# A change to a kernel

A Trainium2 kernel in raw Bass. Each change is traced through the code before it is run; then its result is given, and at the end why.

## The inputs

From the reference program:

~~~python
D_MODEL = 1024
BATCH = 1
SEQ = 512
DEPTH = 1
GRID_W = 64
CTX_LEN = 256
DN_HEADS = 4
DN_DK = 128
DN_DV = 128
DN_QK = DN_HEADS * DN_DK
DN_WIDTH = DN_HEADS * DN_DV
DN_CONV_DIM = 2 * DN_QK + DN_WIDTH
SHORT_CONV = 7
CHUNK = 64
CF_CH = 512
CF_K = 31
D_MIX = DN_WIDTH + CF_CH
OFF_Z = DN_CONV_DIM
OFF_BA = OFF_Z + DN_WIDTH
OFF_CF = OFF_BA + 4 * DN_HEADS
D_IN = OFF_CF + 2 * CF_CH
N_EXPERTS = 64
TOP_K = 6
N_GROUPS = 8
TOPK_GROUPS = 4
D_EXPERT = 256
D_SHARED = 256
ROUTED_SCALE = 2.5
MOE_BLOCK = 128
EPS = 1e-6
DEPTH_2 = 2
N_MIXERS = 2
N_RWKV = (DEPTH_2 + N_MIXERS - 1) // N_MIXERS
N_MLA = DEPTH_2 // N_MIXERS
NORM_EPS = 1e-6
RWKV_HEAD = 64
RWKV_HEADS = D_MODEL // RWKV_HEAD
DECAY_LORA = 64
ICLR_LORA = 64
GN_EPS = 64e-5
N_DIR = 2
MLA_HEADS = 16
QK_NOPE = 64
QK_ROPE = 32
V_HEAD = 64
Q_LORA = 384
KV_LORA = 256
MLA_GATE = MLA_HEADS * V_HEAD
MLA_IN = Q_LORA + KV_LORA + QK_ROPE + MLA_GATE
ROPE_THETA = 10000.0
Q_BLOCK = 128
_drawn_inputs = setup_inputs
def setup_inputs(seed=0):
    out = dict(first_inputs(seed))
    for name, value in second_inputs(seed + 1).items():
        if name != "x":
            out[name + "_2"] = value
    return out
def setup_inputs(seed=0):
    import zlib
    import numpy as np
    out = dict(_drawn_inputs(seed))
    spreads = {}
    factors = {'ctx': 3.147,
     'c_ctx': 4.871,
     'g_mix': 3.051,
     'dn_norm_g': 3.258,
     'cf_ln_g': 3.809,
     'cf_ln_b': 4.56,
     'g_final': 2.72,
     'norm_g_2': 3.564,
     'rwkv_w1_2': 8.0,
     'rwkv_w2_2': 8.0,
     'rwkv_a0_2': 8.0,
     'rwkv_k_k_2': 3.235,
     'rwkv_k_a_2': 3.672,
     'rwkv_lnx_g_2': 7.849,
     'rwkv_lnx_b_2': 8.0,
     'mla_q_norm_g_2': 8.0,
     'mla_w_qb_2': 3.534,
     'mla_kv_norm_g_2': 8.0}
    for name, (base, spread) in spreads.items():
        noise = np.random.default_rng([zlib.crc32(name.encode()), seed]).standard_normal(out[name].shape)
        drawn = base * np.exp(spread * noise) if base else spread * noise
        out[name] = jnp.asarray(drawn.astype(out[name].dtype))
    for name, factor in factors.items():
        out[name] = (out[name] * factor).astype(out[name].dtype)
    return out
~~~

## The kernel

This version passes the check below. Parts that the changes do not touch are left out, as marked.

~~~python
from contextlib import ExitStack, contextmanager
import concourse.bass as bass
from concourse import mybir
F32 = mybir.dt.float32
ALU = mybir.AluOpType
ACT = mybir.ActivationFunctionType
AX = mybir.AxisListType
P = 128
D = 1024
KD = D // P
TC, TX = 256, 512
NT = (TC + TX) // P
JC = TC // P
JX = TX // P
TT = TC + TX
# ... lines 16 to 32 left out
def sbuf(nc, name, shape, dtype):
    USED[name] = USED.get(name, 0) + 1
    return nc.sbuf_tensor(f"{name}_{USED[name]}", shape, dtype)
def held(nc, stack, names):
    return {n: stack.enter_context(nc.semaphore("held_" + n)) for n in names.split()}
@contextmanager
def phase(nc, names, before=None, later=None):
    with ExitStack() as own:
        by_name = {n: own.enter_context(nc.semaphore(n)) for n in names.split()}
# ... lines 42 to 68 left out
MASK_NAMES = ["ident", "ones", "strF", "incF", "strB", "incB", "cumF", "cumB"]
# ... lines 70 to 73 left out
TOKEN_COL = SLOT_COL + NE
SUM_COL = TOKEN_COL + 6 * JX
CONST_COLS = SUM_COL + 2
RC = 32
FA_, FR_, FB_, FK_ = range(4)
SCAN_TILES = (tuple(range(NT)), tuple(range(JC))[::-1] + tuple(range(JC, NT))[::-1])
PAIR_COL = CONST_COLS
# ... lines 81 to 85 left out
def constants():
    import numpy as np
    t = np.arange(P)
    s_, t_ = t[:, None], t[None, :]
    out = np.zeros((P, ALL_COLS), np.float32)
# ... lines 91 to 94 left out
    put(2, s_ < t_)
    put(3, s_ <= t_)
    put(4, s_ > t_)
    put(5, s_ >= t_)
    put(6, (s_ <= t_).astype(np.float32) - (s_ < P // 2))
    put(7, (s_ >= t_).astype(np.float32) - (s_ >= P // 2))
    out[:, MIX_COL + 0] = t < P // 2
    out[:, MIX_COL + 1] = t >= P // 2
    out[:, MIX_COL + 2] = t >= P // 2
    out[:, MIX_COL + 3] = t < P // 2
# ... lines 105 to 111 stand in the diff
        out[:, at:at + 2 * HD + RC] = 1
        out[:, at + HD:at + HD + RC] = (u < s) if d == 0 else (u > s)
        at += 2 * HD + RC
        out[:, at:at + RC + HD] = 1
        out[:, at:at + RC] = (s <= u) if d == 0 else (s >= u)
    out[:, LANE_COL:FUTURE_COL] = np.triu(np.ones((RC, RC)), 1).reshape(1, -1)
    out[:, IOTA_COL:IOTA_COL + P] = np.arange(P)
    out[:, IOTA_COL + P:ALL_COLS] = np.arange(P) * SLOTS
    e = np.arange(RC + 1)[None, :]
    for d in range(2):
# ... lines 122 to 125 left out
    out[:, EYE_COL:IOTA_COL] = t[:, None] % HD == np.arange(HD)[None, :]
# ... lines 127 to 135 left out
    pos = np.arange(TX)
    inv = 1.0 / (10000.0 ** (np.arange(0, half, 2, dtype=np.float32) / half))
    ang = np.concatenate([(pos // GRID_W)[:, None] * inv, (pos % GRID_W)[:, None] * inv], -1)
    cos, sin = np.cos(ang.astype(np.float32)).T, np.sin(ang.astype(np.float32)).T
    for at in (0, 64):
        out[at:at + 32, ROPE_COL:ROPE_COL + TX] = np.concatenate([cos, cos])
        out[at:at + 32, ROPE_COL + TX:ROPE_COL + 2 * TX] = np.concatenate([-sin, sin])
        out[at + 32:at + 64, ROPE_COL:ROPE_COL + TX] = np.concatenate([-sin, sin])
    return out
def rows_of(spec):
    at, where = 0, {}
# ... lines 147 to 158 left out
WCH = 512
RING = 3
class Stream:
    NAMES = " mw0 mw1 mw2 m_bias m_part m_evac m_added m_sum m_row "
    def __init__(self, K, S, buf, items, banks, ring=None):
        self.K, self.S, self.items, self.N = K, S, items, len(items)
        self.ring = buf("mod_ring", [P, min(RING, self.N), KD, WCH]) if ring is None else ring
        self.sums = buf("mod_sums", [P, 2, WCH])
        self.row = buf("mod_row", [2, self.N * WCH])
        self.parts, self.total = banks
        self.w_in = (S["mw0"], S["mw1"], S["mw2"])
    def load_bias(self, sp):
        for c, (_, _, b, n) in enumerate(self.items):
            src = b[n * WCH:(n + 1) * WCH].rearrange("(a n) -> a n", a=1)
            sp.dma_start(self.row[0:2, c * WCH:(c + 1) * WCH], src.broadcast_to([2, WCH])).then_inc(self.S["m_bias"], 16)
    def load(self, sp, c):
        if c >= RING:
            sp.wait_ge(self.S["m_part"], c - RING + 1)
        _, w, _, n = self.items[c]
        sp.dma_start(self.ring[:, c % RING, :, :], w.rearrange("(p k) n -> p k n", k=KD)[:, :, n * WCH:(n + 1) * WCH])\
            .then_inc(self.w_in[c % RING], 16)
    def part(self, pe, c):
        pe.wait_ge(self.w_in[c % RING], 16 * (c // RING + 1))
# ... lines 182 to 190 stand in the diff
        if c >= 2:
            act.wait_ge(self.S["m_sum"], c - 1)
        act.activation(self.sums[:, c % 2, :], self.K.bank[self.parts][:, :], ACT.Copy).then_inc(self.S["m_evac"], 1)
    def add_bias_of(self, pool, c):
        pool.wait_ge(self.S["m_evac"], c + 1)
        own = self.sums[0:2, c % 2, :]
        pool.tensor_tensor(own, own, self.row[0:2, c * WCH:(c + 1) * WCH], ALU.add).then_inc(self.S["m_added"], 1)
    def add_bias(self, pool):
        pool.wait_ge(self.S["m_bias"], 16 * self.N)
        for c in range(self.N):
            self.add_bias_of(pool, c)
    def sum(self, pe, c):
# ... lines 203 to 205 left out
        pe.matmul(self.K.bank[self.total][0:2, :], self.K.const[:, SUM_COL:SUM_COL + 2], self.sums[:, c % 2, :],
# ... lines 207 to 211 left out
def columns_mm(pe, K, bank, row, offs):
    for n, off in enumerate(offs):
        for k in range(KD):
            mm = pe.matmul(bank[:, (n * KD + k) * 2:(n * KD + k) * 2 + 2], row[0:2, off + k * P:off + (k + 1) * P],
                           K.ident[0:2, 0:2], start=True, stop=True)
# ... lines 217 to 227 left out
def opening(K, I, vecs, inv):
# ... lines 229 to 247 left out
    with ExitStack() as c, phase(nc, names) as (block, S):
        buf = lambda name, shape: c.enter_context(sbuf(nc, name, shape, F32))
# ... lines 250 to 254 left out
        def _(sp):
            vectors_in(sp, I, vec, S["vec_in"])
            M.load_bias(sp)
            for n in range(RING):
                M.load(sp, n)
            sp.dma_start(K.const[:, :], I["consts"][:, 0:CONST_COLS]).then_inc(S["consts_in"], 16)
# ... lines 261 to 264 left out
            for where, rows, dst in ((WHERE_A, rows_a, ra), (WHERE_B, rows_b, rb)):
                for name, src in rows.items():
                    sp.dma_start(dst[where[name]:where[name] + src.shape[0], :], src).then_inc(S["rows_in"], 16)
                    n += 1
            M.load(sp, RING)
# ... lines 270 to 300 left out
        def _(pe):
# ... lines 302 to 309 left out
            pe.transpose(K.bank[0][:, 0:N_A], ra[:, :], K.ident[0:N_A, 0:N_A])
            pe.transpose(K.bank[2][:, 0:N_C], rc[:, :], K.ident[0:N_C, 0:N_C])
            pe.transpose(K.bank[1][:, 0:N_B], rb[:, :], K.ident[0:N_B, 0:N_B]).then_inc(S["turned"], 1)
# ... lines 313 to 333 left out
def norm_turn(K, tiles, gain, shift, known, ahead=None, room=()):
    nc = K.nc
    N, ctx = len(tiles), [n for n, j in enumerate(tiles) if j < JC]
    names = "xn_v xn_a turned evac_v evac_a"
    with ExitStack() as c, phase(nc, names) as (block, S):
        xn = list(room)[:N]
        if len(xn) < N:
            own = c.enter_context(sbuf(nc, "norm_xn", [P, N - len(xn), D], F32))
            xn += [own[:, n, :] for n in range(N - len(xn))]
        parts = [(k, 1) for k in range(KD) if ctx] + [(k, 0) for k in range(KD)]
# ... lines 344 to 346 left out
        def source(k, is_ctx):
            if is_ctx:
                return K.bank[k // 2][:, (k % 2) * TC:(k % 2 + 1) * TC], K.hT[:, k, 0:TC]
            return K.bank[x_bank(k)][:, :], K.hT[:, k, TC:TT]
# ... lines 351 to 355 left out
        def _(act):
            for n in range(1, N, 2):
                act.activation(xn[n], K.X[:, tiles[n], :], ACT.Copy, scale=known[:, n:n + 1]).then_inc(S["xn_a"], 1)
            for k, r in parts:
# ... lines 360 to 365 left out
        def _(dve):
            for n in range(0, N, 2):
                dve.tensor_scalar(xn[n], K.X[:, tiles[n], :], known[:, n:n + 1], None, ALU.mult).then_inc(S["xn_v"], 1)
            for k, r in parts:
# ... lines 370 to 375 left out
        def _(pe):
            def ready(n):
                pe.wait_ge(S["xn_a"] if n % 2 else S["xn_v"], n // 2 + 1)
            for n in ctx:
                ready(n)
                for k in range(KD):
                    at = (k % 2) * TC + n * P
                    tr = pe.transpose(K.bank[k // 2][:, at:at + P], xn[n][:, k * P:(k + 1) * P], K.ident)
                    if n == ctx[-1]:
                        tr.then_inc(S["turned"], 1)
            for k in range(KD):
                if ctx and x_bank(k) < 4:
                    pe.wait_ge(S["evac_v"] if x_bank(k) % 2 else S["evac_a"], x_bank(k) // 2 * 2 + 2)
                for q, n in enumerate(range(len(ctx), N)):
                    if k == 0:
                        ready(n)
                    tr = pe.transpose(K.bank[x_bank(k)][:, q * P:(q + 1) * P], xn[n][:, k * P:(k + 1) * P], K.ident)
                tr.then_inc(S["turned"], 1)
UC, UX = TC + 2 * (TAPS // 2), TX + 2 * (TAPS // 2)
# ... lines 395 to 397 left out
MIXER_SEMS = " ".join(f"w_in{i}" for i in range(RING))
def load_mixer(K, I, sp, W, n):
    off, cols = MIXER_LOADS[n]
    w = I["w_in"][0].rearrange("(k p) n -> p k n", p=P)
    sp.dma_start(K.wring[:, n % RING, :, 0:cols], w[:, :, off:off + cols]).then_inc(W[f"w_in{n % RING}"], 16)
def mixer_inputs(K, I, C, zT, cfa, cfs, ba, W):
    nc = K.nc
    loads = MIXER_LOADS
    names = ("pads mm_x mm_c qkv_out conv_x conv_c silu_done plain_out ba_turned ba_out "
             + "tap_c tap_x")
    NU = 3
# ... lines 409 to 415 stand in the diff
        def _(sp):
            for n in range(RING, len(loads)):
                sp.wait_ge(S["mm_x"], 4 * (n - RING + 1))
                load_mixer(K, I, sp, W, n)
        @block.tensor
        def _(pe):
            for f in range(NQKV + n_plain):
                n, m = divmod(f, 4)
                if m == 0:
                    pe.wait_ge(w_in[n % RING], 16 * (n // RING + 1))
                if f >= 4:
                    if f - 4 < NQKV:
                        pe.wait_ge(S["qkv_out"], f - 3)
                    else:
                        pe.wait_ge(S["plain_out"], f - 3 - NQKV)
                if f < NQKV:
                    for k in range(KD):
                        mm = pe.matmul(K.bank[2 * (f % 4) + 1][:, 0:TC], K.wring[:, n % RING, k, m * P:(m + 1) * P],
                                       K.hT[:, k, 0:TC], start=(k == 0), stop=(k == KD - 1))
                    mm.then_inc(S["mm_c"], 1)
                for k in range(KD):
                    mm = pe.matmul(K.bank[2 * (f % 4)][:, :], K.wring[:, n % RING, k, m * P:(m + 1) * P],
                                   K.hT[:, k, TC:TT], start=(k == 0), stop=(k == KD - 1))
                mm.then_inc(S["mm_x"], 1)
# ... lines 440 to 453 stand in the diff
            for a, b in ((0, PAD), (PAD + TC, UC), (UC, UC + PAD), (UC + PAD + TX, UC + UX)):
                pool.memset(U[:, :, a:b], 0.0).then_inc(S["pads"], 1)
        @block.scalar
        def _(act):
            def silu(f):
                act.wait_ge(S["conv_c"], f + 1)
                act.wait_ge(S["conv_x"], f + 1)
                act.activation(C[:, f, :], C[:, f, :], ACT.Silu).then_inc(S["silu_done"], 1)
            for f in range(NQKV):
                if f >= NU:
                    act.wait_ge(S["conv_c"], f - NU + 1)
# ... lines 465 to 467 left out
                act.activation(U[:, f % NU, PAD:PAD + TC], K.bank[2 * (f % 4) + 1][:, 0:TC], ACT.Copy)
                act.activation(U[:, f % NU, UC + PAD:UC + PAD + TX], K.bank[2 * (f % 4)][:, :], ACT.Copy)\
                    .then_inc(S["qkv_out"], 1)
                if f >= 2:
                    silu(f - 2)
            for f in range(NQKV - 2, NQKV):
                silu(f)
            for m in range(n_plain):
                f = NQKV + m
                act.wait_ge(S["mm_x"], f + 1)
                which, q = divmod(m, NCF)
# ... lines 479 to 486 stand in the diff
            tap_done = (S["tap_c"], S["tap_x"])
            for f in range(NQKV):
                dve.wait_ge(S["qkv_out"], f + 1)
                for tap in range(TAPS):
                    col = WHERE_B["dn_conv_w"] + tap * NQKV + f
                    wt = K.colB[:, col:col + 1]
                    for seg, (u0, c0, n, done) in enumerate(((0, 0, TC, S["conv_c"]), (UC, TC, TX, S["conv_x"]))):
                        src, dst = U[:, f % NU, u0 + tap:u0 + tap + n], C[:, f, c0:c0 + n]
                        if tap == 0:
                            ins = dve.tensor_scalar(dst, src, wt, None, ALU.mult)
                        else:
                            dve.wait_ge(tap_done[seg], f * (TAPS - 1) + tap)
                            ins = dve.scalar_tensor_tensor(out=dst, in0=src, scalar=wt, in1=dst,
                                                           op0=ALU.mult, op1=ALU.add)
                        ins.then_inc(done if tap == TAPS - 1 else tap_done[seg], 1)
            dve.wait_ge(S["ba_turned"], 1)
            dve.tensor_copy(ba, K.bank[2][:, 0:NT * 16].rearrange("p (j n) -> p j n", n=16)).then_inc(S["ba_out"], 1)
def between(K, I, vecs, C, Ktok, Vtok, ba, G):
    nc = K.nc
    N, W = 2 * H1, NT * H1
    names = ("sq_done sum_done len_done inv_done turned_a turned_b out_a out_b par_in a_step d_step sums scaled "
             "sel_a sel_set wide_mm wide_out" + Stream.NAMES)
    with ExitStack() as c, phase(nc, names) as (block, S):
        buf = lambda name, shape: c.enter_context(sbuf(nc, name, shape, F32))
        M = Stream(K, S, buf, [(vecs[0], I["w_mod"][0], I["b_mod"][0], n) for n in (10, 11)], (4, 5))
        sel = buf("row_selector", [2, 2, P])
        sq, ln, nk = buf("qk_sq", [P, N, TT]), buf("qk_len", [P, N, NT]), buf("qk_inv", [P, N, NT])
        par, ea = buf("gate_par", [P, 2, 2, H1]), buf("gate_ea", [P, 2, H1])
        a, b, r, g, gl, t = (buf("gate_" + n, [P, 2, NT, H1]) for n in ("a", "b", "r", "g", "gl", "t"))
        sources = [C[:, H1 + n, :] for n in range(2 * H1)]
        into = [Ktok[:, h, :, :] for h in range(H1)] + [Vtok[:, h, :, :] for h in range(H1)]
        by_tile = lambda f: nk[:, f:f + H1, :].rearrange("p h j -> p j h")
        both = by_tile(H1).unsqueeze(1).broadcast_to([P, 2, NT, H1])
# ... lines 520 to 532 left out
        def _(pe):
            for n, src in enumerate(sources):
                for lo, hi, bank, turned, out in ((0, 4, 0, S["turned_a"], S["out_a"]), (4, NT, 1, S["turned_b"], S["out_b"])):
                    if n >= 2:
                        pe.wait_ge(out, n - 1)
                    for j in range(lo, hi):
                        tr = pe.transpose(K.bank[2 * (n % 2) + bank][:, (j - lo) * P:(j - lo + 1) * P],
                                          src[:, j * P:(j + 1) * P], K.ident)
                    tr.then_inc(turned, 1)
# ... lines 542 to 565 left out
        def _(act):
# ... lines 567 to 593 left out
            for d in range(2):
                step(act.activation(G["beta"][:, d, :, :], ba[:, :, d * 8:d * 8 + 4], ACT.Sigmoid))
# ... lines 596 to 603 left out
        def _(dve):
# ... lines 605 to 612 left out
            for d in range(2):
                dt = par[:, 1, d:d + 1, :].broadcast_to([P, NT, H1])
                ins = dve.tensor_tensor(a[:, d, :, :], ba[:, :, d * 8 + 4:d * 8 + 8], dt, ALU.add)
# ... lines 616 to 648 left out
def conformer(K, I, vecs, cfa, cfs, cfT):
# ... lines 650 to 652 left out
    with ExitStack() as c, phase(nc, names) as (block, S):
        buf = lambda name, shape: c.enter_context(sbuf(nc, name, shape, F32))
        M = Stream(K, S, buf, [(vecs[0], I["w_mod"][0], I["b_mod"][0], n) for n in range(4, 10)], (4, 5))
        sel = buf("row_selector", [2, 2, P])
        y = c.enter_context(sbuf(nc, "cf_glu", [P, NCF, TX], F32))
        z = c.enter_context(sbuf(nc, "cf_conv", [P, NCF, TX], F32))
        rms = c.enter_context(sbuf(nc, "cf_rms", [P, TX], F32))
        inv = c.enter_context(sbuf(nc, "cf_inv", [P, TX], F32))
# ... lines 661 to 755 left out
def delta_blocks(K, C, G, O, St, LT, IT, QE, lane_in, lane_out):
# ... lines 757 to 761 left out
    with ExitStack() as c, phase(nc, names) as (block, S):
        buf = lambda name, shape: c.enter_context(sbuf(nc, "db_" + name, shape, F32))
# ... lines 764 to 775 left out
        KK_, QK_, RG_, RB_ = (0, 1), (2, 3), (4, 5), (6, 7)
# ... lines 777 to 780 left out
        def _(sp):
            for n, (j, d) in enumerate(units):
                sp.wait_ge(S["lt_out"], n + 1)
                for b in range(B):
                    r = slice(b * RC, (b + 1) * RC)
# ... lines 786 to 822 left out
        def _(pe):
            def rows(j):
                for d in range(2):
# ... lines 826 to 829 left out
                    for h in range(H1):
                        tr = pe.transpose(K.bank[RG_[d]][:, h * P:(h + 1) * P], column("cumg", d, j, h), K.ident)
                    tr.then_inc(rows_mm[d], 1)
                for d in range(2):
                    if j:
                        pe.wait_ge(S["be_out"], 2 * (j - 1) + d + 1)
                    for h in range(H1):
                        tr = pe.transpose(K.bank[RB_[d]][:, h * P:(h + 1) * P], column("bn", d, j, h), K.ident)
                    tr.then_inc(rows_mm[d], 1)
# ... lines 839 to 925 left out
def delta_states(K, Ktok, Vtok, G, O, St, LT, IT, QE, lane_out):
# ... lines 927 to 931 left out
    with ExitStack() as c, phase(nc, names) as (block, S):
        buf = lambda name, shape: c.enter_context(sbuf(nc, "ds_" + name, shape, F32))
# ... lines 934 to 937 left out
        at = lambda bank, h: bank[:, h * P:(h + 1) * P]
# ... lines 939 to 947 left out
        def _(sp):
            for i in range(N):
                for d in range(2):
                    sp.wait_ge(S["z_zero"], nth(i, d))
                    for b in range(B):
                        r = slice(b * RC, (b + 1) * RC)
# ... lines 954 to 985 left out
        def _(pe):
            def turn(i, d):
# ... lines 988 to 991 left out
                for h in range(H1):
                    mm = pe.transpose(at(K.bank[A_[d]], h), Z[:, i % 2, d, h, :], K.ident)
# ... lines 994 to 1145 left out
def output_projection(K, srcT, w, gates, tiles, first_col, L, wb, delta=None, final=None):
    nc = K.nc
    with ExitStack() as c, phase(nc, "mm_done gated added sq_done v_step rms_done turned head_out g_in x_sq x_rms x_step normed stored", L) as (block, S):
        t = c.enter_context(sbuf(nc, "wo_gated", [P, 2, 512], F32))
        w_in = (S["wo_in0"], S["wo_in1"])
        units = [(n, j) for n in range(2) for j in tiles]
        N = len(tiles)
        xs = c.enter_context(sbuf(nc, "wo_stats", [P, 3, NT], F32))
# ... lines 1154 to 1158 left out
        if delta:
            O, nq, free = delta
            sq = free[:, :, :, :].rearrange("p h j n -> p (h j n)")[:, 0:JX * H1 * DK].rearrange("p (j n) -> p j n", j=JX)
            st = c.enter_context(sbuf(nc, "dr_stats", [P, 3, JX * H1], F32))
# ... lines 1163 to 1165 left out
            def _(act):
# ... lines 1167 to 1169 left out
                for i, j in enumerate(tiles):
# ... lines 1171 to 1174 left out
        if final:
            g, out = final
            gb = c.enter_context(sbuf(nc, "wo_gain", [P, D], F32))
            spare = c.enter_context(sbuf(nc, "wo_junk", [P, D], F32))
            @block.scalar
            def _(act):
                for i, j in enumerate(tiles):
# ... lines 1182 to 1186 left out
        def _(sp):
            for n in range(1 if final else 0, 2):
                load_out(w, sp, L, wb, n)
            if final:
                sp.dma_start(gb[:, :], g.partition_broadcast(P)).then_inc(S["g_in"], 16)
                for i, j in enumerate(tiles):
# ... lines 1193 to 1196 left out
        def _(pe):
            if delta:
                pe.wait_ge(S["v_step"], 6)
                for h in range(H1):
                    for j in range(JX):
                        tr = pe.transpose(K.bank[4 + h][:, j * P:(j + 1) * P], O[:, j, h * DK:(h + 1) * DK], K.ident)
                    tr.then_inc(S["turned"], 1)
# ... lines 1204 to 1213 left out
        def _(dve):
# ... lines 1215 to 1230 left out
            def norm(i):
# ... lines 1232 to 1235 left out
                x = K.X[:, tiles[i], :]
# ... lines 1237 to 1270 left out
class NextMods:
    SEMS = "vec_in vec_zero mod_silu sh_in" + Stream.NAMES
    def __init__(self, K, I, Wb, H):
        flat = Wb[:, 1:AT_ONCE, :, :].rearrange("p s w n -> p (s w n)")
        ring = flat[:, 0:RING * KD * WCH].rearrange("p (r k n) -> p r k n", r=RING, k=KD)
        at, self.H = RING * KD * WCH, H
        sums = flat[:, at:at + 2 * WCH].rearrange("p (a n) -> p a n", a=2)
        row = flat[0:2, at + 2 * WCH:at + 8 * WCH]
# ... lines 1279 to 1281 left out
        self.M = Stream(K, H, lambda name, shape: place[name],
                        [(self.silu, I["mod_w_2"][0], I["mod_b_2"][0], n) for n in range(6)], (4, 5), ring)
# ... lines 1284 to 1291 left out
def router(K, I, wt, kept, R, rw, bias, mods, Wb, shared):
    nc, M = K.nc, mods.M
    with ExitStack() as c, phase(nc, "mm_done sig_done v_step", R, mods.H) as (block, S):
        buf = lambda name, shape: c.enter_context(sbuf(nc, "rt_" + name, shape, F32))
# ... lines 1296 to 1301 left out
        def _(sp):
            for n in range(1, RING):
# ... lines 1304 to 1309 left out
        def _(pool):
            pool.memset(mods.silu, 0.0).then_inc(S["vec_zero"], 1)
            pool.wait_ge(S["m_bias"], 16 * M.N)
            for n in range(RING):
                M.add_bias_of(pool, n)
        @block.tensor
        def _(pe):
            pe.wait_ge(S["in_done"], 48)
            for j in range(JX):
                for k in range(KD):
                    mm = pe.matmul(K.bank[0][:, j * NE:(j + 1) * NE], K.hT[:, k, TC + j * P:TC + (j + 1) * P],
# ... lines 1321 to 1323 left out
            for n in range(RING):
# ... lines 1325 to 1327 left out
            M.sum(pe, RING - 1)
        @block.scalar
        def _(act):
# ... lines 1331 to 1337 left out
            for n in range(RING):
# ... lines 1339 to 1341 left out
            M.to_row(act, RING - 1)
# ... lines 1343 to 1389 left out
def dispatch(K, wt, kept, w_of, extra, order, h_rows, idx, to_row, Wb, src, acc, mods, next_mods, gate_rows, steps, Hg, G):
# ... lines 1391 to 1395 left out
    with ExitStack() as c, phase(nc, names, mods.H, G) as (block, S):
        buf = lambda name, shape, dt=F32: c.enter_context(sbuf(nc, "dp_" + name, shape, dt))
        pos, fits, run, m, pr, slot = (buf(n, [P, JX, NE]) for n in ("pos", "fits", "run", "m", "pr", "slot"))
        to_f = buf("to", [P, TOP_K, JX])
        cnt, more, upto, away, near = (buf(n, [P, NE]) for n in ("cnt", "more", "upto", "away", "near"))
        key, beats, rank, base, halves, room, over, at_rank = (
            buf(n, [P, NE]) for n in ("key", "beats", "rank", "base", "halves", "room", "over", "at_rank"))
        own = buf("own", [P, 2])
# ... lines 1404 to 1417 left out
        def _(pe):
# ... lines 1419 to 1430 left out
            M.part(pe, RING)
# ... lines 1432 to 1435 left out
            for n in range(RING + 1, M.N):
# ... lines 1437 to 1439 left out
            for j in range(JX):
# ... lines 1441 to 1443 left out
                for k in range(KD):
                    tr = pe.transpose(K.bank[2 + 4 * (j % 2) + k // 4][:, (k % 4) * P:(k % 4 + 1) * P],
                                      K.hT[:, k, TC + j * P:TC + (j + 1) * P], K.ident)
                tr.then_inc(S["h_mm"], 1)
# ... lines 1448 to 1453 left out
            for m in range(2):
# ... lines 1455 to 1462 left out
                for w in range(2):
                    for k in range(KD):
                        mm = pe.matmul(K.bank[up_bank[m][w]][:, :],
                                       Wb[:, 0, w, k * DE + m * P:k * DE + (m + 1) * P],
                                       K.hT[:, k, TC:TT], start=(k == 0), stop=(k == KD - 1))
# ... lines 1468 to 1482 left out
        def _(act):
            M.evac(act, RING)
            for n in range(RING + 1, M.N):
# ... lines 1486 to 1505 left out
        def _(sp):
            for n in range(RING, M.N):
# ... lines 1508 to 1526 left out
        def _(pool):
            for n in range(RING, M.N):
# ... lines 1529 to 1537 left out
        def _(dve):
# ... lines 1539 to 1542 left out
            step.put(dve.scalar_tensor_tensor(out=own[0:NE, 0:1], in0=K.const[0:NE, TOKEN_COL:TOKEN_COL + 1],
# ... lines 1544 to 1547 left out
            dve.tensor_scalar(beats[0:NE, :], key[0:NE, :], own[0:NE, 0:1], None, ALU.is_lt).then_inc(S["beaten"], 1)
# ... lines 1549 to 1552 left out
            step(dve.tensor_scalar(own[0:NE, 1:2], K.bank[1][0:NE, COUNT_COL + 1:COUNT_COL + 2], float(HOME), None, ALU.mult))
            dve.tensor_scalar(at_rank[0:NE, :], first[0:NE, :], own[0:NE, 1:2],
# ... lines 1555 to 1585 left out
            step(dve.tensor_scalar(number[:, :, :], K.const[:, TOKEN_COL:SUM_COL].rearrange("p (k j) -> p k j", j=JX),
# ... lines 1587 to 1642 left out
def turn_rows(pe, K, Hg, banks):
    for k in range(KD):
        tr = pe.transpose(K.bank[banks[k // 4]][:, (k % 4) * P:(k % 4 + 1) * P], Hg[:, k::KD], K.ident)
    return tr
def gate_and_up(pe, bank, XT, groups):
    for k in range(KD):
        for W, at, n in groups:
# ... lines 1650 to 1652 left out
def turn_act(pe, K, bank, a):
    for m in range(2):
        tr = pe.transpose(bank[:, m * P:(m + 1) * P], a[:, m::2], K.ident)
    return tr
def down_half(pe, bank, aT, groups, h):
    for m in range(2):
        for W, at, n in groups:
# ... lines 1660 to 1693 left out
def all_experts(K, B, idx, to_row, h_rows, ys, order, src, G):
# ... lines 1695 to 1698 left out
    with phase(nc, names, G) as (block, S):
# ... lines 1700 to 1704 left out
        T_, U_, A_, Y_ = (0, 1), (2, 3), 4, (5, 6)
# ... lines 1706 to 1850 left out
def further_experts(K, B, cols, idx, to_row, h_rows, ys, q, owners):
    nc = K.nc
    names = "gu0 gu1 dn0 dn1 cols_set got0 got1 turned xt_a xt_b up_done silu_done act_done at_mm at_done down_done y_a y_b st0 st1"
    with phase(nc, names) as (block, S):
        Wb, Hg, XT, act_, aT, sg, yb = B
        gu, dn, got, st = ([S[n + "0"], S[n + "1"]] for n in ("gu", "dn", "got", "st"))
        T_, U_, A_, Y_ = (0, 1), (2, 3), 4, (5, 6)
        at = [[2 * p + n for n in range(2)] for p in range(2)]
# ... lines 1859 to 1958 left out
def combine(K, I, acc, ys, w_of, spare, inv):
# ... lines 1960 to 1963 left out
    with ExitStack() as c, phase(nc, names) as (block, S):
        buf = lambda name, shape: c.enter_context(sbuf(nc, name, shape, F32))
# ... lines 1966 to 1968 left out
        def _(sp):
            for n, (j, h) in enumerate(LOADS):
                k = slice(h * TOP_K // 2, (h + 1) * TOP_K // 2)
# ... lines 1972 to 2031 left out
def mixture(K, I, scratch):
# ... lines 2033 to 2038 left out
    with ExitStack() as c:
        sb = lambda name, shape, dt=F32, s=c: s.enter_context(sbuf(nc, name, shape, dt))
# ... lines 2041 to 2048 left out
        spare = K.hT[:, :, :].rearrange("p k t -> p (k t)")
# ... lines 2050 to 2098 left out
def rwkv_heads(K, I, rw, fm, lane_in, lane_out, Dg, bonus, tokens, H, E, wr, w2):
    nc = K.nc
    CH, CT, NC = P // RC, KD, TT // RC
    SEGS = ((0, 512), (512, TT))
# ... lines 2103 to 2106 left out
    with ExitStack() as c, phase(nc, names, H) as (block, S):
        buf = lambda name, shape: c.enter_context(sbuf(nc, "rh_" + name, shape, F32))
# ... lines 2109 to 2114 left out
        sums, C = buf("sums", [P, TT]), buf("upto", [P, NC, RC + 1])
# ... lines 2116 to 2123 left out
        lanes_at = lambda n: flat(K.hT)[:, n * RC * RC:(n + 1) * RC * RC].rearrange("p (s t) -> p s t", t=RC)
        lin, wk, lm = (lanes_at(0), lanes_at(1)), (lanes_at(2), lanes_at(3)), lanes_at(4)
        pr = [flat(K.hT)[:, 5 * RC * RC + n * RC * RC // 4:5 * RC * RC + (n + 1) * RC * RC // 4] for n in range(2)]
# ... lines 2127 to 2129 left out
        own = (slice(1, RC + 1), slice(0, RC))
        before = (slice(0, RC), slice(1, RC + 1))
# ... lines 2132 to 2208 left out
        def _(pe):
            def heads_of_two(ct, part):
                s = ct % 2
                if part == "k":
# ... lines 2213 to 2216 left out
                    for b, (t0, t1) in enumerate(SEGS):
                        if ct and b:
                            pe.wait_ge(S["a_out"], 4 * ct)
                        for k in range(KD):
                            mm = pe.matmul(K.bank[b][:, 0:t1 - t0], rk_w(s)[:, 1, k, :], lerp[:, 0, k, t0:t1],
                                           start=(k == 0), stop=(k == KD - 1))
                        mm.then_inc(S["k_mm"], 1)
                elif part == "hs":
# ... lines 2225 to 2228 left out
                    for b, (t0, t1) in ((7, SEGS[0]), (3, SEGS[1])):
                        at = 256 * (b == 3)
                        mm = pe.matmul(K.bank[b][:, at:at + t1 - t0], K.const[:, MIX_COL + 4:SLOT_COL], SQ[:, t0:t1],
                                       start=True, stop=True)
                    mm.then_inc(S["hs_mm"], 1)
                elif part in ("w", "a"):
# ... lines 2235 to 2244 left out
                    for seg, (t0, t1) in enumerate(SEGS):
                        for d in range(2):
                            ks = slice(d * LORA, (d + 1) * LORA)
                            out = low_rank_at(d, seg)
                            mm = pe.matmul(out, w2[ks, s, n, :], low[ks, t0:t1], start=True, stop=True)
                    mm.then_inc(S["w_mm"] if n == 0 else S["a_mm"], 1)
                else:
# ... lines 2252 to 2256 left out
                    t0, t1 = SEGS[seg]
                    for k in range(KD):
                        mm = pe.matmul(K.bank[2 + seg][:, 0:t1 - t0], rk_w(s)[:, 0, k, :], lerp[:, 1, k, t0:t1],
                                       start=(k == 0), stop=(k == KD - 1))
                    mm.then_inc(S["r_mm"], 1)
            def cross(ct):
                pe.wait_ge(S["a_out"], 4 * (ct + 1))
                pe.wait_ge(S["f_ab"], 4 * (ct + 1))
                for n, (i, d, j) in enumerate(units):
                    for ch in range(CH):
                        at = j * P + ch * RC
                        for q in range(2):
                            r = slice(q * HD, (q + 1) * HD)
# ... lines 2270 to 2278 left out
            for a in range(2):
                if a:
                    pe.wait_ge(S["lerped"], 1 + a)
                for k in range(KD):
                    if a == 0:
                        pe.wait_ge(S["lerp_k"], k + 1)
                    for b, (t0, t1) in enumerate(SEGS):
                        mm = pe.matmul(K.bank[4 + 2 * a + b][:, 0:t1 - t0], w1[:, a, k, :], lerp[:, a, k, t0:t1],
# ... lines 2287 to 2289 left out
                if a == 0:
                    pe.wait_ge(S["par_in"], 16 * 7)
                    pe.transpose(K.bank[0][:, 0:7 * KD], rows[:, :], K.ident[0:7 * KD, 0:7 * KD]).then_inc(S["par_mm"], 1)
# ... lines 2293 to 2327 left out
        def _(act):
# ... lines 2329 to 2338 left out
            def sigmoids(ct, dst, base, mm, out):
                act.wait_ge(mm, ct + 1)
                for d in range(2):
                    for seg, (t0, t1) in enumerate(SEGS):
                        src = low_rank_at(d, seg)
                        act.activation(dst[:, d, t0:t1], src, ACT.Sigmoid, bias=par[:, base + d, ct:ct + 1])\
                            .then_inc(out, 1)
            for a in range(2):
                for b, (t0, t1) in enumerate(SEGS):
                    act.wait_ge(S["lora_mm"], 2 * a + b + 1)
                    act.activation((tw, ta)[a][:, t0:t1], K.bank[4 + 2 * a + b][:, 0:t1 - t0],
                                   (ACT.Tanh, ACT.Copy)[a]).then_inc(S["lora_out"], 1)
            act.wait_ge(S["par_out"], 1)
            for ct in range(CT):
                if ct:
                    act.wait_ge(S["f_ab"], 4 * ct)
                for seg, (t0, t1) in enumerate(SEGS):
                    act.wait_ge(S["k_mm"], 2 * ct + seg + 1)
                    src = K.bank[seg][:, 0:t1 - t0]
                    act.activation(KK[:, t0:t1], src, ACT.Copy, scale=par[:, KK_P, ct:ct + 1]).then_inc(S["kk_out"], 1)
                    act.activation(Kb[:, t0:t1], src, ACT.Copy).then_inc(S["k_out"], 1)
# ... lines 2360 to 2415 left out
        def _(dve):
            step = Chain(dve, S["v"])
            lane = Chain(dve, S["lane_step"])
            h = K.hT
# ... lines 2420 to 2425 left out
            for t0, t1 in ((0, TC), (TC, TT)):
                dve.tensor_copy(xx[:, :, t0:t0 + 1], h[:, :, t0 + 1:t0 + 2])
                dve.tensor_copy(xx[:, :, t1 - 1:t1], h[:, :, t1 - 2:t1 - 1]).then_inc(S["edges"], 1)
            dve.wait_ge(S["edges"], 2)
            for k in range(KD):
                for t0, t1 in ((0, TC), (TC, TT)):
                    dve.tensor_tensor(xx[:, k, t0 + 1:t1 - 1], h[:, k, t0:t1 - 2], h[:, k, t0 + 2:t1], ALU.add)\
# ... lines 2433 to 2445 left out
            for q in range(2):
                r = slice(q * HD, (q + 1) * HD)
# ... lines 2448 to 2452 left out
            def features(ct):
# ... lines 2454 to 2458 left out
                for b, (t0, t1) in ((7, SEGS[0]), (3, SEGS[1])):
                    at = 256 * (b == 3)
                    dve.tensor_scalar(SQ[:, t0:t1], K.bank[b][:, at:at + t1 - t0], 1e-24, 1.0, ALU.max, ALU.mult)\
                        .then_inc(S["ss_out"], 1)
                for d in range(2):
# ... lines 2464 to 2468 left out
                    for n in range(2):
                        part = slice(n * TT // 2, (n + 1) * TT // 2)
# ... lines 2471 to 2509 left out
                for d in range(2):
                    dve.tensor_tensor(chunks(F[:, d, FB_, :]), chunks(A[:, d, :]), E[:, d, 1, :, own[d]], ALU.mult)\
# ... lines 2512 to 2515 left out
                for d in range(2):
                    step.put(dve.tensor_tensor(chunks(F[:, d, FK_, :]), chunks(SG[:, d, :]), E[:, d, 1, :, own[d]], ALU.mult))
# ... lines 2518 to 2520 left out
                for d in range(2):
                    ins = dve.tensor_tensor(chunks(F[:, d, FR_, :]), chunks(R[:, :]), E[:, d, 0, :, own[d]], ALU.mult)
# ... lines 2523 to 2565 left out
def rwkv_scan(K, I, rw, Y, fm, lane_out, Dg):
# ... lines 2567 to 2571 left out
    with ExitStack() as c, phase(nc, names) as (block, S):
        buf = lambda name, shape: c.enter_context(sbuf(nc, "rs_" + name, shape, F32))
# ... lines 2574 to 2588 left out
        E_, O_ = slice(0, HD), slice(HD, P)
        vside = (slice(HD, HD + RC), slice(RC, HD))
        sside = (slice(HD + RC, P), slice(0, RC))
# ... lines 2592 to 2594 left out
        def _(sp):
            def load(u, half):
                i, d, j = units[u]
                g = 8 * u + 4 * half
                ks, hs = slice(4 * half, 4 * half + 4), slice(8 * half, 8 * half + 8)
# ... lines 2600 to 2612 left out
                for ch in range(CH):
                    rs = slice(ch * RC, (ch + 1) * RC)
# ... lines 2615 to 2626 left out
            def store(u, q):
                d, j, b = units[u][1], units[u][2], (CH * u + q) // 2
                sp.wait_ge(S["y_out"], b + 1)
                for m in range(2):
                    t0 = j * P + chunk(u, q - 1 + m) * RC
                    for hg in range(2):
                        at = (2 * m + hg) * RC
                        sp.dma_start(Y[d, t0:t0 + RC, hg * 512:(hg + 1) * 512], yb[at:at + RC, b % 2, :])\
# ... lines 2635 to 2654 left out
        def _(pool):
            pool.memset(TB[:, :, :], 0.0).then_inc(S["zeroed"], 1)
            pool.memset(AM[:, :, :], 0.0).then_inc(S["zeroed"], 1)
            for u in range(N):
                for half in range(2):
# ... lines 2660 to 2662 left out
                    ks = slice(4 * half, 4 * half + 4)
# ... lines 2664 to 2776 left out
        def _(dve):
# ... lines 2778 to 2816 left out
            dve.tensor_copy(every(RI[:, :, :, :])[:, :, RC:W], wide(slice(0, P))).then_inc(S["preset"], 1)
# ... lines 2818 to 2879 left out
def rwkv_readout(K, I, rw, Y, bonus, tokens, gate_rows):
# ... lines 2881 to 2883 left out
    with ExitStack() as c, phase(nc, names) as (block, S):
        buf = lambda name, shape: c.enter_context(sbuf(nc, "ro_" + name, shape, F32))
# ... lines 2886 to 2896 left out
        T_, M_ = (0, 1), ((2, 3), (4, 5))
        xs = buf("token_stats", [P, 2, NT])
        @block.sync
        def _(sp):
            def load(j):
                s, rows = j % 2, slice(j * P, (j + 1) * P)
# ... lines 2903 to 2944 left out
        def _(pe):
            def turn(j):
# ... lines 2947 to 2950 left out
                for k in range(KD):
                    tr = pe.transpose(K.bank[T_[k // 4]][:, (k % 4) * P:(k % 4 + 1) * P],
                                      y[:, j % 2, k * P:(k + 1) * P], K.ident)
                tr.then_inc(S["turned"], 1)
# ... lines 2955 to 3031 left out
        def _(dve):
# ... lines 3033 to 3058 left out
            def add(j, half):
                u, n = 2 * j + half, slice(half * 512, (half + 1) * 512)
# ... lines 3061 to 3084 left out
def rwkv_layer(K, I, scratch, dbg):
    nc = K.nc
    rw, Y = scratch["rwkv"], scratch["y"]
    with ExitStack() as c:
        sb = lambda name, shape, s=c: s.enter_context(sbuf(nc, name, shape, F32))
        Dg, bonus = sb("rwkv_decay", [P, 2, KD, TT // RC]), sb("rwkv_bonus", [P, KD, NT, 2])
        fm, lane_in, lane_out = scratch["features"], scratch["lane_in"], scratch["lane_out"]
        with ExitStack() as c2:
            K.hT = sb("hT", [P, KD, TT], c2)
# ... lines 3094 to 3113 left out
def mla_inputs(K, I, qc, kvc, ssq, gT, kT, L, ws, pool_):
# ... lines 3115 to 3117 left out
    with ExitStack() as c, phase(nc, names, L) as (block, S):
# ... lines 3119 to 3173 left out
        def _(dve):
# ... lines 3175 to 3184 left out
            for h, r in enumerate((slice(NOPE, QK), slice(0, ROPE))):
                for s in range(2):
                    dve.tensor_copy(kT[r, s, h, 0:TC], K.bank[2][r, 0:TC]).then_inc(S["pe_out"], 1)
# ... lines 3188 to 3190 left out
                for s in range(2):
                    dve.tensor_tensor(kT[r, s, h, TC:TT], t[r, 0, :], t[r, 1, :], ALU.add).then_inc(S["pe_out"], 1)
# ... lines 3193 to 3203 left out
def mla_latents(K, I, qc, kvc, ssq, qcT, kvT, A):
# ... lines 3205 to 3207 left out
    with ExitStack() as c, phase(nc, "mean rms_done inv_done normed turned out") as (block, S):
# ... lines 3209 to 3236 left out
        def _(pe):
            for u, (which, j) in enumerate(units):
# ... lines 3239 to 3241 left out
                for k in range((NQ, NKV)[which]):
                    tr = pe.transpose(K.bank[u % 4][:, k * P:(k + 1) * P], (qc, kvc)[which][:, j, k * P:(k + 1) * P],
                                      K.ident)
                tr.then_inc(S["turned"], 1)
def attention(K, I, qcT, kvT, gT, kT, oT, pool_, A, L):
# ... lines 3247 to 3251 left out
    with ExitStack() as c, phase(nc, names, A) as (block, S):
# ... lines 3253 to 3288 left out
        def _(pe):
# ... lines 3290 to 3335 left out
            def turn(p, n):
# ... lines 3337 to 3342 left out
                for qt in range(4):
                    tr = pe.transpose(K.bank[4 + g % 2][:, qt * P:(qt + 1) * P],
                                      Pm[:, p % 2, 4 * h + qt, kt * P:(kt + 1) * P], K.ident)
                tr.then_inc(S["turned"], 1)
# ... lines 3347 to 3485 left out
                K.hT = sb("hT", [P, KD, TT], c3)
# ... lines 3487 to 3501 left out
def build(nc, I, out, scratch, dbg=None, stop=None):
    USED.clear()
    K = Kernel()
    K.nc = nc
# ... lines 3506 to 3508 left out
        K.const = sb("const", [P, CONST_COLS])
        K.colA, K.colB = sb("param_cols_a", [P, N_A]), sb("param_cols_b", [P, N_B])
        K.colC = sb("param_cols_c", [P, N_C])
        K.eps, K.one, K.gneps = sb("eps", [P, 1]), sb("one", [P, 1]), sb("gneps", [P, 1])
        K.X = sb("tokens", [P, NT, D])
        K.mods = sb("mod_cols", [P, 2, 2, KD, 2])
        K.gate = sb("mod_gate", [P, 2, D])
        K.next_mods = sb("next_mods", [P, 2, KD, 2])
        K.inv = sb("token_inv", [P, NT])
        K.psum = c.enter_context(nc.psum_tensor("psum", [P, 8 * 512], F32))
        K.bank = [K.psum[:, i * 512:(i + 1) * 512] for i in range(8)]
        part = lambda n: K.const[:, n * P:(n + 1) * P]
        K.ident, K.ones = part(0), part(1)
        K.inc, K.cum = (part(3), part(5)), (part(6), part(7))
        by4 = lambda ap: ap.unsqueeze(1).broadcast_to([P, 4, P])
        K.ident4 = by4(K.ident)
        K.incl4, K.strict4 = (by4(part(3)), by4(part(5))), (by4(part(2)), by4(part(4)))
        K.mask2 = [K.const[:, n * P:(n + 2) * P].rearrange("p (b t) -> p b t", b=2) for n in (2, 4)]
        K.before = part(2)
        K.zeros = sb("zeros", [P, NE])
        K.cos = [K.const[at:at + 32, ROPE_COL:ROPE_COL + TX] for at in (64, 0)]
        K.sin = [K.const[at:at + 32, ROPE_COL + TX:ROPE_COL + 2 * TX] for at in (64, 0)]
        K.same_head = K.const[:, MIX_COL + 4:SLOT_COL].unsqueeze(1).broadcast_to([P, 2, P])
        K.cross = [[by4(K.const[:, CROSS_COL + (d * LEVELS + n) * P:CROSS_COL + (d * LEVELS + n + 1) * P])
                    for n in range(LEVELS)] for d in range(2)]
# ... lines 3534 to 3547 left out
    if dbg is None or name not in dbg:
# ... lines 3549 to 3554 left out
def first_model(K, I, scratch, dbg, stop):
    nc = K.nc
    cols = lambda name, n, off=0: K.colA[:, WHERE_A[name] + off:WHERE_A[name] + off + n]
    with ExitStack() as c1:
# ... lines 3559 to 3565 left out
        with ExitStack() as c:
            C = sb("conv_out", [P, NQKV, TT], c)
            ba = sb("ba", [P, NT, 16], c)
# ... lines 3569 to 3571 left out
                    K.hT = sb("hT", [P, KD, TT], c3)
# ... lines 3573 to 3582 left out
            O = sb("delta_out", [P, JX, H1 * DK], c)
# ... lines 3584 to 3606 left out
        K.hT = c.enter_context(sbuf(nc, "hT", [P, KD, TT], F32))
# ... lines 3608 to 3635 left out
~~~

## The check

Each version is built for the chip and then run in the instruction-level simulator with its race detector on. The run must end, and the outputs must be finite and agree with the reference within bounds. A version can fail by a data race, a semaphore race, a deadlock, NaN or inf, wrong values, a read of memory that it has not written, or a refusal by the build. The simulator fills memory that was never written with NaN and refuses most reads of bytes that still belong to an earlier tile.

## Change 1, to the kernel above

~~~diff
--- before.py
+++ after.py
@@ -105,7 +105,7 @@
     out[:, MIX_COL + 4:SLOT_COL] = (s_ // HD == t_ // HD)
     out[:, SLOT_COL:TOKEN_COL] = np.arange(NE) * HOME
     out[:, TOKEN_COL:SUM_COL] = np.arange(SUM_COL - TOKEN_COL) * P + t[:, None]
-    out[:, SUM_COL:CONST_COLS] = t[:, None] % 64 == np.arange(2)[None, :]
+    out[:, SUM_COL:CONST_COLS] = t[:, None] % RC == np.arange(2)[None, :]
     s, u = t[:, None] % RC, np.arange(RC)[None, :]
     for d in range(2):
         at = PAIR_COL + d * (LANE_COL - PAIR_COL) // 2
@@ -182,9 +182,9 @@
         if c:
             pe.wait_ge(self.S["m_evac"], c)
         for k in range(KD):
-            at = 64 * (k % 2)
-            mm = pe.matmul(self.K.bank[self.parts][at:at + 64, :], self.items[c][0][:, k, :],
-                           self.ring[:, c % RING, k, :], start=(k < 2), stop=(k >= KD - 2))
+            at = RC * (k % 4)
+            mm = pe.matmul(self.K.bank[self.parts][at:at + RC, :], self.items[c][0][:, k, 0:RC],
+                           self.ring[:, c % RING, k, :], start=(k < 4), stop=(k >= KD - 4))
         mm.then_inc(self.S["m_part"], 1)
     def evac(self, act, c):
         act.wait_ge(self.S["m_part"], c + 1)
@@ -409,7 +409,8 @@
     with ExitStack() as c, phase(nc, names, W) as (block, S):
         w_in = (S["w_in0"], S["w_in1"], S["w_in2"])
         U = c.enter_context(sbuf(nc, "conv_in", [P, NU, UC + UX], F32))
-        baT = c.enter_context(sbuf(nc, "baT", [16, TT], F32))
+        baT = c.enter_context(sbuf(nc, "baT", [P, 2 * P], F32))
+        BA_TILES = ((0, 2), (2, 4), (4, 5), (5, 6))
         PAD = TAPS // 2
         n_plain = NCF * 3
         @block.sync
@@ -440,14 +441,17 @@
             n = len(loads) - 1
             pe.wait_ge(w_in[n % RING], 16 * (n // RING + 1))
             pe.wait_ge(S["plain_out"], n_plain)
-            for b0, t0, t1 in ((0, 0, TC), (1, TC, TT)):
-                for k in range(KD):
-                    mm = pe.matmul(K.bank[b0][0:16, 0:t1 - t0], K.wring[:, n % RING, k, 0:16], K.hT[:, k, t0:t1],
-                                   start=(k == 0), stop=(k == KD - 1))
+            for k in range(KD):
+                for g, (j0, j1) in enumerate(BA_TILES):
+                    mm = pe.matmul(K.bank[0][g * RC:g * RC + 16, 0:(j1 - j0) * P], K.wring[:, n % RING, k, 0:16],
+                                   K.hT[:, k, j0 * P:j1 * P], start=(k == 0), stop=(k == KD - 1))
             mm.then_inc(S["mm_x"], 1)
-            pe.wait_ge(S["plain_out"], n_plain + 2)
-            for j in range(NT):
-                tr = pe.transpose(K.bank[2][:, j * 16:(j + 1) * 16], baT[:, j * P:(j + 1) * P], K.ident[0:16, 0:16])
+            pe.wait_ge(S["plain_out"], n_plain + len(BA_TILES))
+            for g, (j0, j1) in enumerate(BA_TILES):
+                own = slice(g * RC, g * RC + 16)
+                for j in range(j0, j1):
+                    tr = pe.transpose(K.bank[2][:, j * 16:(j + 1) * 16], baT[own, (j - j0) * P:(j - j0 + 1) * P],
+                                      K.ident[own, own])
             tr.then_inc(S["ba_turned"], 1)
         @block.gpsimd
         def _(pool):
@@ -479,8 +483,10 @@
                 dst, func = ((zT, ACT.Silu), (cfa, ACT.Copy), (cfs, ACT.Sigmoid))[which]
                 act.activation(dst[:, q, :], K.bank[2 * (f % 4)][:, :], func).then_inc(S["plain_out"], 1)
             act.wait_ge(S["mm_x"], NQKV + n_plain + 1)
-            act.activation(baT[:, 0:TC], K.bank[0][0:16, 0:TC], ACT.Copy).then_inc(S["plain_out"], 1)
-            act.activation(baT[:, TC:TT], K.bank[1][0:16, :], ACT.Copy).then_inc(S["plain_out"], 1)
+            for g, (j0, j1) in enumerate(BA_TILES):
+                own = slice(g * RC, g * RC + 16)
+                act.activation(baT[own, 0:(j1 - j0) * P], K.bank[0][own, 0:(j1 - j0) * P], ACT.Copy)\
+                    .then_inc(S["plain_out"], 1)
         @block.vector
         def _(dve):
             dve.wait_ge(S["pads"], 4)
~~~

### Trace

1. The diff, hunk by hunk.
- `constants`: the two selector columns at `SUM_COL` go from `% 64` to `% RC` (32).
- `Stream.part`: four accumulation groups of 32 partitions in `bank[parts]` replace two of 64; `lhsT` is cut to `[:, k, 0:RC]`; `start=(k < 4)`, `stop=(k >= KD - 4)`. Semaphores are unchanged.
- `mixer_inputs` allocation: `baT` goes from `[16, 768]` to `[128, 256]`; new `BA_TILES`.
- TensorE: four interleaved groups in `bank[0]` at partitions 0, 32, 64, 96; the wait becomes `plain_out >= n_plain + 4`; six transposes into `bank[2]` take `baT` and `K.ident` from four start partitions.
- ScalarE: four copies `bank[0]` to `baT`, each incrementing `plain_out`.

2. `part`, run by hand with KD = 8. k = 0..3 write partitions 0:32, 32:64, 64:96, 96:128 with `start=True`; k = 4..7 write the same four with `start=False, stop=True`. Does a later start clear an earlier group? The Trainium skill, "PSUM — Partial Sum Buffer", states that the first matmul of a group clears the bits of the bank only on the quadrants it writes. Each group owns one quadrant, so k = 4 adds onto k = 0 and k = 7 onto k = 3. Each output is [32, 512] fp32, one bank wide. All operands start at SBUF partition 0 with K = 128, so these are column tiles of one row tile, on disjoint partitions.

3. Is everything that `evac` reads written? It copies `K.bank[self.parts][:, :]`, 128 partitions by 512 columns. Four groups of 32 partitions cover all 128. `m_part` rides on the k = 7 matmul, and matmuls complete in program order. The wait `m_evac >= c` before chunk c still guards the overwrite.

4. The selector. `t % 32 == [0, 1]` puts ones at partitions 0, 32, 64, 96 in column 0 and 1, 33, 65, 97 in column 1. `sum` then adds four partials per row: k pairs (0,4), (1,5), (2,6), (3,7), all eight. `add_bias_of` adds only to `sums[0:2]`, so the bias enters once. Partitions 2..31 of each quadrant come from columns 2..31 of the vector tile and are multiplied by zero; `pool.memset(mods.silu, 0.0)` zeroes them for one stream. The lines that fill `vecs` are left out; the new slice reads a subset of the 64 columns read before. `RC = 32` is a module name defined before `constants` runs.

5. Space. `baT` now takes 256 × 4 = 1024 bytes per partition against 3072. It shrinks.

6. The ba matmuls. NT = 6, and `BA_TILES` gives tokens 0:256, 256:512, 512:640, 640:768. Outputs: g = 0 partitions 0:16, columns 0:256; g = 1 32:48, 0:256; g = 2 64:80, 0:128; g = 3 96:112, 0:128. At k = 0 four starts fall on four different quadrants; k = 1..7 accumulate, each on its own bits. Output starts 0/32/64/96 are the legal column tile positions. Is `bank[0]` free? `pe.wait_ge(S["plain_out"], n_plain)` follows all plain evacuations, and the earlier `qkv_out` waits cover the rest of the readers. `mm_x` is incremented on the last matmul (k = 7, g = 3), reaching `NQKV + n_plain + 1`, the value ScalarE waits for.

7. The four copies. Each reads `bank[0][own, 0:(j1 - j0) * P]`, exactly the region written in step 6, and writes `baT` on the same partitions. All four come after the `mm_x` wait, so no TensorE write to `bank[0]` is in flight. `plain_out` climbs from `n_plain` to `n_plain + 4`, all from ScalarE, and TensorE waits for the last value. The count matches and one engine supplies it.

8. Values of the transposes. j = 0, 1 read `baT[0:16, 0:128]` and `[0:16, 128:256]`; j = 2, 3 read `baT[32:48, ...]` likewise; j = 4 reads `baT[64:80, 0:128]`; j = 5 reads `baT[96:112, 0:128]`. All were written in step 7; the unwritten `baT[64:, 128:256]` is never read. `K.ident[32:48, 32:48]` is a 16×16 identity that starts at the same partition as the data. Outputs land at `bank[2]` columns 0:16 up to 80:96 on all 128 partitions, in the token-tile order that `dve.tensor_copy(ba, ...)` expects. Nothing accumulates.

9. Do those six transposes collide with one another? The Trainium skill, "TensorE: Matmul & The Clock Gate", states that the row tile follows the partition where the operands start in SBUF, and that small-K matmuls in distinct row groups run concurrently, starting a few nanoseconds apart. With K = 16 and starts 0, 0, 32, 32, 64, 96, the six transposes occupy four row tiles. Before the change `baT[:, ...]` and `K.ident[0:16, 0:16]` put all six in row tile 0.

10. Where do the four row tiles write? Every output is `K.bank[2][:, j * 16:(j + 1) * 16]`: bank 2, all four quadrants. The Trainium skill, "PSUM — Partial Sum Buffer", states that different row tiles may not access the same bank at the same time, that software must synchronise them, and that two such writes into one bank and quadrant were measured to raise the collision error at four or more fp32 columns. Each write here is 16 columns wide. Disjoint columns do not help, since the hazard is per bank and quadrant.

11. Is there a line that separates them? The loop holds only `pe.transpose`. The single wait, `plain_out >= n_plain + len(BA_TILES)`, stands before the first transpose. The single increment, `tr.then_inc(S["ba_turned"], 1)`, is on the last. Nothing stands between j = 1 (row tile 0) and j = 2 (row tile 32), nor between j = 3, 4 and 5. In-order start and completion do not prevent overlap in time. The pair j = 1, j = 2 is an unsynchronised conflict on bank 2.

12. Remaining places. `dve.wait_ge(S["ba_turned"], 1)` still orders the read of `bank[2]` after the last transpose. The removed block carried two `plain_out` increments and their wait, both replaced. `bank[1]` is merely no longer used here.

13. Weighing. The column-tiled groups, the selector, the counts and the written regions close on printed lines, so wrong values, NaN and deadlock are not expected. All tile positions are legal multiples of 32 matching the operands, which makes a refusal by the build the lesser risk, though it would come earlier. The fault present on every schedule is the run of transposes from four row tiles into `bank[2]` with no wait between them. The forecast is a PSUM bank conflict reported at the third transpose in `mixer_inputs`.

Verdict before the run: it fails with a data race (chance of passing: 27 in 100).

### Result

The version failed with a data race.

~~~text
PsumBankConflict: PSUM bank conflict (core 0): PE WRITE(psum) and the earlier PE WRITE(psum) both use PSUM bank 2, partitions 0-31, and nothing orders them: the earlier instruction is PE instruction #425 and engine PE is only synchronized with PE instructions through #423. PSUM collision: two Tensor Engine matmuls from different row tiles (stationary operands at SBUF partitions 0 and 32, tiling mode 32x128) write the same PSUM bank quadrant (partitions 0-127 and 0-127) without ordering. The PE array runs different row tiles of one tiling mode concurrently; on trn2 this is NRT error 1004 (PSUM_COLLISION) at 4 or more fp32 columns per matmul and silently wrong sums at 1-2 columns.
Prior Instruction I-772 :  PE Matmult out=[dt.float32@psum_set+1040:[[4096, 128], [1, 16]]] in=[dt.float32@const_1_set:[[4062, 16], [1, 16]], dt.float32@baT_1_set+128:[[256, 16], [1, 128]]] start_tensor_calc=True stop_tensor_calc=True is_transpose=True tile_size=(32, 128) tile_position=(0, 0) 
Current Instruction I-773 :  PE Matmult out=[dt.float32@psum_set+1056:[[4096, 128], [1, 16]]] in=[dt.float32@const_1_set+130016:[[4062, 16], [1, 16]], dt.float32@baT_1_set+8192:[[256, 16], [1, 128]]] start_tensor_calc=True stop_tensor_calc=True is_transpose=True tile_size=(32, 128) tile_position=(32, 0) 
~~~

## Trying a fix

Step 11 of the trace found this: I-772 is j = 1 from baT[0:16] at tile position (0, 0), I-773 is j = 2 from baT[32:48] at (32, 0). Both write bank 2, and a wait must separate each pair of row tiles.

~~~diff
--- before.py
+++ after.py
@@ -449,9 +449,11 @@
             pe.wait_ge(S["plain_out"], n_plain + len(BA_TILES))
             for g, (j0, j1) in enumerate(BA_TILES):
+                if g:
+                    pe.wait_ge(S["ba_turned"], g)
                 own = slice(g * RC, g * RC + 16)
                 for j in range(j0, j1):
                     tr = pe.transpose(K.bank[2][:, j * 16:(j + 1) * 16], baT[own, (j - j0) * P:(j - j0 + 1) * P],
                                       K.ident[own, own])
-            tr.then_inc(S["ba_turned"], 1)
+                tr.then_inc(S["ba_turned"], 1)
         @block.gpsimd
         def _(pool):
@@ -506,5 +508,5 @@
                                                            op0=ALU.mult, op1=ALU.add)
                         ins.then_inc(done if tap == TAPS - 1 else tap_done[seg], 1)
-            dve.wait_ge(S["ba_turned"], 1)
+            dve.wait_ge(S["ba_turned"], len(BA_TILES))
             dve.tensor_copy(ba, K.bank[2][:, 0:NT * 16].rearrange("p (j n) -> p j n", n=16)).then_inc(S["ba_out"], 1)
 def between(K, I, vecs, C, Ktok, Vtok, ba, G):
~~~

The last transpose of each group increments ba_turned, and group g starts only after g increments, so no two row tiles write bank 2 unordered. The increments reach 4, the value the vector engine now awaits before its copy. No wait needs a later increment, so no deadlock follows. The risk left is a fault hidden later, in the left-out users of the four-group Stream; the printed ones give the right sums. Chance of passing: 88 in 100.

The patched version passed the check.

The pass confirms that the three waits on `ba_turned` order the four row tiles, and that the layout of `BA_TILES` gives right values; it was not run on a chip. The patch cures the fault and gives up only the overlap between row tiles. "a wait must separate each pair of row tiles" is too strong: a PSUM bank for each row tile would also meet the rule. The printed lines show no other place to mend.

## Why change 1 failed

The rule is the one that step 10 takes from the PSUM page: two TensorE writes from different row tiles may not access one bank and quadrant unsynchronised. The page gives error 1004 as measured at four or more fp32 columns, so the same error is to be expected on a chip. The kernel before the change was protected because `baT` and `K.ident[0:16, 0:16]` always started at partition 0.

The trace in hindsight. Steps 9 to 11 decided it, and they hold. Step 4 rested on left-out lines: those that fill `vecs` and the shape of the vector tile. The first result settles the doubt of step 13, since the build accepted the tile positions. The patched version keeps the `Stream.part` and selector changes and the `ba` layout unaltered and passes, which supports steps 2 to 4 and 6 to 8 in the simulator only.

To carry over. When a change moves the SBUF operands of consecutive matmuls or transposes to different start partitions (0, 32, 64, 96), list the PSUM bank and quadrants each one writes. Writes from different row tiles of one tiling mode into one bank and quadrant need a wait or an explicit drain between them, even when their columns are disjoint.
